# A change to a kernel

A Trainium2 kernel in Tile. Each change is traced through the code before it is run; then its result is given, and at the end why.

## The inputs

From the reference program:

~~~python
D_MODEL = 1024
BATCH = 1
SEQ = 2048
DEPTH = 1
HEAD_DIM = 64
RWKV_HEADS = 4
RWKV_N = 64
RWKV_W = RWKV_HEADS * RWKV_N
RWKV_DECAY_RANK = 64
RWKV_AAA_RANK = 64
RWKV_GATE_RANK = 128
RWKV_LN_EPS = 64e-5
MLSTM_HEADS = 4
MLSTM_DV = 64
MLSTM_DK = 32
MLSTM_W = MLSTM_HEADS * MLSTM_DV
MLSTM_CONV = 4
MLSTM_CHUNK = 64
GATE_SOFTCAP = 15.0
SWA_Q_HEADS = 4
SWA_KV_HEADS = 2
SWA_WINDOW = 128
SWA_W = SWA_Q_HEADS * HEAD_DIM
SWA_KV_W = SWA_KV_HEADS * HEAD_DIM
FOX_HEADS = 4
FOX_W = FOX_HEADS * HEAD_DIM
ATTN_BLOCK = 128
REL_BUCKETS = 32
REL_MAX_DIST = 128
D_FF = 2816
FFN_CONV = 3
NORM_EPS = 1e-6
RWKV_SPLITS = (RWKV_W, RWKV_W, RWKV_W, RWKV_DECAY_RANK, RWKV_AAA_RANK, RWKV_GATE_RANK)
MLSTM_SPLITS = (2 * MLSTM_HEADS * MLSTM_DK, MLSTM_W, MLSTM_W, MLSTM_HEADS, MLSTM_HEADS)
SWA_SPLITS = (SWA_W, SWA_KV_W, SWA_KV_W)
FOX_SPLITS = (FOX_W, FOX_W, FOX_W, FOX_HEADS)
GROUP_SPLITS = (sum(RWKV_SPLITS), sum(MLSTM_SPLITS), sum(SWA_SPLITS), sum(FOX_SPLITS))
~~~

The reference program's inputs, by name, type and shape:

~~~text
x: float32 [1, 2048, 1024]
w_in: float32 [1, 1024, 3084]
w_out: float32 [1, 1024, 1024]
norm_mix_pre: float32 [1, 1024]
norm_mix_post: float32 [1, 1024]
norm_ffn_pre: float32 [1, 1024]
norm_ffn_post: float32 [1, 1024]
rwkv_mu: float32 [1, 1024]
rwkv_w0: float32 [1, 256]
rwkv_w_up: float32 [1, 64, 256]
rwkv_a0: float32 [1, 256]
rwkv_a_up: float32 [1, 64, 256]
rwkv_g_up: float32 [1, 128, 256]
rwkv_k_k: float32 [1, 256]
rwkv_k_a: float32 [1, 256]
rwkv_r_k: float32 [1, 4, 64]
rwkv_ln_w: float32 [1, 256]
rwkv_ln_b: float32 [1, 256]
mlstm_conv_w: float32 [1, 4, 256]
mlstm_conv_b: float32 [1, 256]
mlstm_b_i: float32 [1, 4]
mlstm_b_f: float32 [1, 4]
mlstm_norm: float32 [1, 256]
swa_sinks: float32 [1, 4]
fox_b_f: float32 [1, 4]
rel_bias: float32 [32, 4]
ffn_w_up: float32 [1, 1024, 5632]
ffn_conv_w: float32 [1, 3, 2816]
ffn_conv_b: float32 [1, 2816]
ffn_w_down: float32 [1, 2816, 1024]
~~~

## The kernel

This version passes the check below. Parts that the changes do not touch are left out, as marked.

~~~python
import math
from contextlib import ExitStack
import numpy as np
import concourse.bass as bass
import concourse.tile as tile
from concourse import mybir
F32 = mybir.dt.float32
F16 = mybir.dt.float16
BF16 = mybir.dt.bfloat16
F32R = mybir.dt.float32r
I32 = mybir.dt.int32
AF = mybir.ActivationFunctionType
# ... lines 13 to 17 left out
T, D, P, C, KT = 2048, 1024, 128, 512, 8
NC = T // C
NSUB = C // P
DFF, NF = 2816, 22
W = 256
# ... lines 23 to 118 left out
class Trunk:
# ... lines 120 to 123 left out
    def pool(self, ctx, name, bufs=1, space=None, side=None):
        kw = {} if space is None else {"space": space}
        if side is not None:
# ... lines 127 to 130 left out
    def setup(self):
# ... lines 132 to 163 left out
        by = lambda p, n: [[d.tile([p, C], F32, name=f"{n}{h}{c}") for c in range(NC)] for h in range(4)]
# ... lines 165 to 192 left out
    def split_w(self, pool, tag, srcs, n, ug, bufs=None):
        nc = self.nc
        kw = {} if bufs is None else {"bufs": bufs}
# ... lines 196 to 208 left out
        if ug is None:
# ... lines 210 to 241 left out
    def split_t(self, x, sc, h, out):
        nc = self.nc
        if sc is None:
# ... lines 245 to 251 left out
    def norm_u(self, pool, x, n, grow, U, i, h=None, bufs=1):
        nc = self.nc
        if h is None:
# ... lines 255 to 278 left out
    def stage1(self):
# ... lines 280 to 283 left out
        U = self.U = [up.tile([P, 2, KT, C], F16, name=f"U{c}") for c in range(NC)]
# ... lines 285 to 287 left out
        with ExitStack() as cx:
# ... lines 289 to 296 left out
            def unorm(c):
                self.small = sx
                for i in range(NSUB):
                    x, h = None, None
                    if c < NC - 1:
                        slot = lambda n, k: U[n].rearrange("p s k c -> p (s k c)")[:, k * 2 * D:(k + 1) * 2 * D]
                        x, h = (slot(3, i), slot(2, i)) if c < NC - 2 else (slot(3, i % 2), slot(3, 2 + i % 2))
# ... lines 304 to 313 left out
            for c in range(NC):
                if c < NC - 1:
# ... lines 316 to 321 left out
                if c == NC - 1:
# ... lines 323 to 364 left out
    def rwkv_mix(self, c, j, w, cy):
# ... lines 366 to 369 left out
        if self.carry is None:
# ... lines 371 to 393 left out
    def rwkv_unit(self, c, hp, half):
# ... lines 395 to 584 left out
        if self.ST[hp] is None:
# ... lines 586 to 619 left out
    def fillers(self, ctx):
# ... lines 621 to 629 left out
        def cm(j, fn, cs=range(NC), w=None):
# ... lines 631 to 636 left out
        def tm(srcs, n, fn, cs=range(NC), w=None):
            w = w or self.split_w(fb, "fv", srcs, n * KT, self.ug[:, 0:1], bufs=1)
            for c in cs:
                for i2 in range(2):
# ... lines 641 to 644 left out
                    t0 = c * NSUB + 2 * i2
# ... lines 646 to 649 left out
        def plain(dst, mul):
            def f(c, cs, ps, un):
                z = zs()
                if mul is None:
# ... lines 654 to 702 left out
            return f
        def vparts(dst, sc, pv, n, rs, un):
            z = fp.tile([P, 2, n // 64, 2, 64], F16, name="zp", tag="zs", bufs=4)
            v = pv[:, :, 0:n].rearrange("p i (h d) -> p i h d", d=64)
            for i in range(2):
                nc.scalar.activation(out=z[:, i, :, 0], in_=v[:, i], func=AF.Copy, scale=2.0 ** -20)
                nc.vector.scalar_tensor_tensor(out=z[:, i, :, 1], in0=v[:, i], scalar=2.0 ** -20, in1=z[:, i, :, 0], op0=ALU.mult, op1=ALU.subtract)
            nc.vector.tensor_scalar(out=sc, in0=un, scalar1=2.0 ** 20, scalar2=None, op0=ALU.mult)
            nc.sync.dma_start(out=rows(dst, rs), in_=z.rearrange("p i h n d -> p i (h n d)"))
        def vf(t0, rs, pv, un):
            vparts(self.vF, self.vsc[:, 1:2], pv, 256, rs, un)
        def vg(t0, rs, pv, un):
            vparts(self.vS, self.vsc[:, 0:1], pv, P, rs, un)
            nc.vector.scalar_tensor_tensor(out=self.gt12[:, t0:t0 + 2], in0=pv[:, :, P:P + 12], scalar=un, in1=self.pr["b12"].unsqueeze(1).to_broadcast([P, 2, 12]),
                                           op0=ALU.mult, op1=ALU.add)
        def vm(t0, rs, pv, un):
            for i in range(2):
                z = fp.tile([P, 324], F32, name="vm", tag="zs", bufs=4)
                z65 = z[:, 0:260].rearrange("p (h d) -> p h d", d=65)
                nc.gpsimd.memset(z65[:, :, 64:65], 1.0)
                nc.gpsimd.memset(z[:, 260:324], 0.0)
                nc.scalar.activation(out=z65[:, :, 0:64], in_=pv[:, i].rearrange("p (h d) -> p h d", h=4), func=AF.Copy, scale=un)
                nc.sync.dma_start(out=self.vM[(t0 + i) * P:(t0 + i + 1) * P], in_=z)
        def om(t0, rs, pv, un):
            nu = self.small.tile([P, 1], F32, name="nu")
            nc.vector.tensor_scalar(out=nu, in0=un, scalar1=-1.0, scalar2=None, op0=ALU.mult)
            z = zs()
            nc.scalar.activation(out=z, in_=pv.rearrange("p i n -> p (i n)"), func=AF.Exp, scale=nu)
            self.sigm(z)
            zv = z.rearrange("p (i n) -> p i n", i=2)
            nc.gpsimd.tensor_tensor(out=zv, in0=zv, in1=mnorm.unsqueeze(1).to_broadcast([P, 2, 256]), op=ALU.mult)
            nc.sync.dma_start(out=rows(self.oM, rs), in_=zv)
        A = self.A
        two = lambda a: [x for x in a.rearrange("p (a b) -> a p b", a=2)]
        pieces = lambda a, m: [a[:, i * (a.shape[1] // m):(i + 1) * (a.shape[1] // m)] for i in range(m)]
        tm(pieces(A["w_vg"], 2), 140, vg)
        sf = self.small
        self.gates(cm_)
        self.small = sf
        for n in range(3):
            cm(10 + n, plain(self.zS[n], 0.125 if n < 2 else None))
        with ExitStack() as cs:
            self.swa_setup(cs)
            for c in range(NC):
                self.swa_chunk(c)
            self.small = sf
            tm(pieces(A["w_tm"][0], 2), 256, vm)
            cm(8, conv(0))
            tm(pieces(A["w_tm"][1], 2), 256, om)
            cm(9, conv(1))
            self.o_weights(fb)
        self.mlstm_setup(cm_)
        self.mlstm()
        self.small = sf
        tm(pieces(A["w_tm"][2], 2), 256, vf)
        self.cm_ = cm_
        def heads(n):
            self.small = sf
            cm(15 + n, fk(n))
            cm(13 + n, fq(n))
        heads(0)
        self.fill_heads = heads
    def stage2(self):
        with ExitStack() as co:
            self.cr_.close()
            keep = self.pool(self.ctx, "keep_n")
            self.sn = self.pool(self.ctx, "small_n", bufs=4)
            with ExitStack() as ck:
                self.fk = self.pool(ck, "fk")
                items = [(h, c) for c, hs in ((0, (0, 1)), (1, (0, 1)), (0, (2, 3)), (1, (2, 3)), (2, range(4)), (3, range(4))) for h in hs]
                self.fox_pools(ck, 6, 4, 6)
                self.fox_setup()
                self.fox_items = iter(items)
                self.fox(3, True)
                self.fill_heads(1)
                self.twice = False
                self.cm_.close()
                self.cf.close()
                self.cu.close()
                self.psfs.append(self.pool(ck, "ps_a1", bufs=2, space=PSUM))
# ... lines 783 to 794 stand in the diff
            self.sd = keep.tile([P, 2], F32, name="sd")
            self.sf = keep.tile([P, NC, 2], F32, name="sf")
            u2b = self.pool(self.cb, "u2b")
# ... lines 798 to 804 stand in the diff
        e = pool.tile(list(x.shape), F32, name=name + "e")
        nc.vector.scalar_tensor_tensor(out=e, in0=x, scalar=-1.0, in1=x, op0=ALU.mult, op1=ALU.min)
        nc.scalar.activation(out=e, in_=e, func=AF.Exp)
        nc.scalar.activation(out=e, in_=e, func=AF.Ln, bias=1.0)
        ll = pool.tile(list(x.shape), F32, name=name)
        nc.vector.scalar_tensor_tensor(out=ll, in0=x, scalar=0.0, in1=e, op0=ALU.min, op1=ALU.subtract)
        return ll
    def gates_f(self, kp, psp):
        nc = self.nc
        N = 64
        cst = kp.tile([N, P + 64], F32, name="fcst")
        lo, _ = _COFF["ltri"]
        nc.sync.dma_start(out=cst[:, P:], in_=self.A["cst"][0:N, _CGR["G"][0] + lo:_CGR["G"][0] + lo + 64])
        nc.vector.memset(cst[:, 0:P], 1.0)
        lx = self.logsig(kp, self.gt12[:, :, 8:12], "lx")
        L = kp.tile([P, 4, 16], F32, name="fL")
        nc.vector.tensor_copy(out=L, in_=lx.rearrange("p i h -> p h i"))
        ps = psp.tile([P, C], F32, name="psf", tag="psx")
        nc.tensor.transpose(ps[0:N, 0:P], L.rearrange("p h i -> p (h i)"), self.ident)
        x = kp.tile([N, 2, P], F32, name="fx")
        nc.vector.tensor_copy(out=x[:, 0], in_=ps[0:N, 0:P])
        nc.vector.tensor_tensor_scan(x[:, 1], cst[:, 0:P], x[:, 0], 0.0, ALU.mult, ALU.add)
        xb = x[:, 1]
        ps = psp.tile([P, C], F32, name="psf", tag="psx")
        nc.tensor.matmul(ps[0:N, 0:1], lhsT=cst[:, P:], rhs=xb[:, P - 1:P], start=True, stop=True)
        mp = kp.tile([N, 1], F32, name="fmp")
        nc.vector.tensor_copy(out=mp, in_=ps[0:N, 0:1])
        nc.vector.tensor_scalar(out=xb, in0=xb, scalar1=mp, scalar2=None, op0=ALU.add)
        xh = kp.tile([N, 2, P], F32R, name="fxh")
        nc.vector.tensor_copy(out=xh[:, 0], in_=xb)
        nc.vector.tensor_tensor(out=xh[:, 1], in0=xb, in1=xh[:, 0].bitcast(F32), op=ALU.subtract)
        mo = kp.tile([2, C], F32, name="mone")
        nc.vector.memset(mo, -1.0)
        for h in range(4):
            for c in range(NC):
                nc.scalar.dma_start(out=self.kB[h][c][64:66], in_=mo)
        for n in range(2):
            for h in range(4):
                for c in range(NC):
                    i = 16 * h + NSUB * c
                    nc.sync.dma_start(out=self.kB[h][c][66 + n].rearrange("(i t) -> i t", t=P), in_=xh[i:i + NSUB, n].bitcast(F32))
    def gates_m(self, kp, tp, psp):
        nc = self.nc
        self.consts(kp, "M")
        self.consts(tp, "G")
        g = self.gt12
        N = 64
        e = tp.tile([P, 16, 8], F32, name="ge")
        nc.scalar.activation(out=e, in_=g[:, :, 0:8], func=AF.Exp, scale=2.0 / 15.0)
        nc.vector.tensor_scalar(out=e, in0=e, scalar1=1.0, scalar2=None, op0=ALU.add)
        nc.vector.reciprocal(out=e, in_=e)
        nc.vector.tensor_scalar(out=e, in0=e, scalar1=-30.0, scalar2=15.0, op0=ALU.mult, op1=ALU.add)
        lf = self.logsig(tp, e[:, :, 4:8], "lf")
        L3 = tp.tile([P, 2, 4, 16], F32, name="L3")
        for n, s in enumerate((e[:, :, 0:4], lf)):
            nc.vector.tensor_copy(out=L3[:, n], in_=s.rearrange("p i h -> p h i"))
        ps = psp.tile([P, C], F32, name="psm", tag="psx")
        for n in range(2):
            nc.tensor.transpose(ps[0:N, n * P:(n + 1) * P], L3[:, n].rearrange("p h i -> p (h i)"), self.ident)
        LG = tp.tile([N, 2, P], F32, name="LG")
        nc.scalar.copy(out=LG.rearrange("p n t -> p (n t)"), in_=ps[0:N, 0:2 * P])
        one = tp.tile([N, P], F32, name="one")
        nc.vector.memset(one, 1.0)
        LI, LF = LG[:, 0], LG[:, 1]
        b = tp.tile([N, P], F32, name="gb")
        nc.vector.tensor_tensor_scan(b, one, LF, 0.0, ALU.mult, ALU.add)
        m = tp.tile([N, P], F32, name="gmx")
        nc.vector.tensor_tensor_scan(m, LF, LI, NEG, ALU.add, ALU.max)
        ps = psp.tile([P, C], F32, name="psm", tag="psx")
        nc.tensor.transpose(ps[0:1, 0:N], b[:, P - 1:P], self.ident[0:N, 0:N])
        nc.tensor.transpose(ps[0:1, N:2 * N], m[:, P - 1:P], self.ident[0:N, 0:N])
        r = tp.tile([1, 4, N], F32, name="gr")
        nc.vector.tensor_copy(out=r[:, 0:2].rearrange("p a n -> p (a n)"), in_=ps[0:1, 0:2 * N])
        for h in range(4):
            sl = slice(16 * h, 16 * h + 16)
            nc.vector.tensor_tensor_scan(r[:, 2, sl], r[:, 0, sl], r[:, 1, sl], 0.0, ALU.add, ALU.max)
        nc.vector.memset(r[:, 3], 0.0)
        h16 = lambda t: t.rearrange("p (h i) -> p h i", h=4)
        nc.vector.tensor_copy(out=h16(r[:, 3])[:, :, 1:16], in_=h16(r[:, 2])[:, :, 0:15])
        ps = psp.tile([P, C], F32, name="psm", tag="psx")
# ... lines 885 to 930 left out
    def mlstm(self):
        f = self.mlstm_front(0)
        for t in range(NC * NSUB):
            g = self.mlstm_front(t + 1) if t + 1 < NC * NSUB else None
# ... lines 935 to 1023 left out
    def swa_chunk(self, c):
        nc, wk, pss, small = self.nc, self.sw, self.psx, self.ss
        def front(i):
            t = c * NSUB + i
# ... lines 1028 to 1076 left out
        def back(i, PT, sm, sv):
# ... lines 1078 to 1089 left out
            t = c * NSUB + i
            nc.sync.dma_start(out=self.y[t * P:(t + 1) * P, 512:768], in_=yo.rearrange("p h d -> p (h d)"))
        f = front(0)
        for i in range(NSUB):
            g = front(i + 1) if i + 1 < NSUB else None
# ... lines 1095 to 1102 left out
    def fox_setup(self):
# ... lines 1104 to 1112 left out
        self.V2 = self.fk.tile([P, NC * NSUB, 4, 129], F16, name="FV")
        nc.gpsimd.memset(self.V2[:, :, :, 128:129], 1.0)
        for c in range(NC):
            cs, ts = slice(c * C, (c + 1) * C), slice(c * NSUB, (c + 1) * NSUB)
            for h in range(4):
                nc.scalar.dma_start(out=self.V2[:, ts, h, 0:128], in_=self.vF[cs, h * P:(h + 1) * P].rearrange("(i p) d -> p i d", p=P))
# ... lines 1119 to 1141 left out
    def fox_front(self, hp, c):
        nc, small = self.nc, self.sf
        qa, qb, K = self.ops = self.fox_load(hp, c)
        mx = small.tile([P, NSUB, 4], F32, name="fmx", bufs=3)
        for i in range(NSUB):
            isl = slice(i * P, (i + 1) * P)
            for b in range(c + 1):
# ... lines 1149 to 1155 left out
                if b < c or i < NSUB - 1:
                    yield
        mr = small.tile([P, 2, NSUB], F32R, name="fmr", bufs=3)
        if c > 0:
            mn = small.tile([P, NSUB], F32, name="fmn", bufs=3)
# ... lines 1161 to 1166 left out
        for i in range(NSUB):
            nc.tensor.matmul(ps[64:66, i * P:(i + 1) * P], lhsT=mr[:, :, i].bitcast(F32), rhs=self.ident, start=True, stop=True)
        nc.scalar.copy(out=qb[64:66], in_=ps[64:66])
        yield
    def fox_back(self, hp, c, ops):
        nc, wk, small = self.nc, self.fw, self.sf
        qa, qb, K = ops
        po = [self.pso.tile([P, C], F32, name="pso") for n in range(2)]
        hs = {}
        ns, lag = 4 * (c + 1), 2
        def num(s):
            b, ks = s // NSUB, slice(s % NSUB * P, s % NSUB * P + P)
            o = max(0, s - 4 * c) * P
            ps = self.fox_bank()
            nc.tensor.matmul(ps[:, o:], lhsT=K[b][0][:, ks], rhs=qa[:, o:], start=True, stop=False)
            nc.tensor.matmul(ps[:, o:], lhsT=K[b][1][:, ks], rhs=qb[:, o:], start=False, stop=b < c)
            if b == c:
                nc.tensor.matmul(ps[:, o:o + P], lhsT=self.fmask[:, 0], rhs=self.fmask[:, 1], start=False, stop=True)
            e = wk.tile([P, C], F32, name="fP", bufs=self.fbufs[1])
            nc.scalar.activation(out=e[:, o:], in_=ps[:, o:], func=AF.Exp, scale=-1.0, bias=self.ln2k)
            h = hs[s] = wk.tile([P, 2, C], F16, name="fhl", bufs=self.fbufs[2])
            nc.scalar.copy(out=h[:, 0, o:], in_=e[:, o:])
            eng = nc.gpsimd if s % 3 == 1 else nc.vector
            eng.tensor_tensor(out=h[:, 1, o:], in0=e[:, o:], in1=h[:, 0, o:], op=ALU.subtract)
        def pv(s):
            h = hs.pop(s)
            for i in range(max(0, s - 4 * c), NSUB):
                for n in range(2):
                    nc.tensor.matmul(po[i // 2][:, i % 2 * 129:i % 2 * 129 + 129], lhsT=h[:, n, i * P:(i + 1) * P], rhs=self.V2[:, s, hp],
                                     start=s == 0 and n == 0 and i % 2 == 0, stop=s == 4 * c + i and n == 1 and i % 2 == 1)
            for m in range(2):
                if s == 4 * c + 2 * m + 1:
                    out(m)
        def out(m):
            v = po[m][:, 0:258].rearrange("p (i d) -> p i d", i=2)
            rd = small.tile([P, 2], F32, name="frd", bufs=4)
            nc.vector.reciprocal(out=rd.unsqueeze(2), in_=v[:, :, 128:129])
            nc.vector.tensor_scalar(out=rd, in0=rd, scalar1=self.vsc[:, 1:2], scalar2=None, op0=ALU.mult)
            yo = wk.tile([P, 2, 64], F32, name="yfox", bufs=4)
            nc.scalar.copy(out=yo, in_=v[:, :, 0:64])
            nc.vector.tensor_tensor(out=yo, in0=v[:, :, 64:128], in1=yo, op=ALU.add)
            nc.vector.tensor_tensor(out=yo, in0=yo, in1=rd.unsqueeze(2).to_broadcast([P, 2, 64]), op=ALU.mult)
            r = c * C + m * W
            self.mark = nc.scalar.dma_start(out=self.y[r:r + W, 768 + hp * 64:768 + hp * 64 + 64].rearrange("(i p) d -> p i d", p=P), in_=yo)
        for s in range(ns + lag):
            if s < ns:
                num(s)
            if s >= lag:
                pv(s - lag)
            yield
    def fox(self, n, first=False):
        if first:
            self.item = next(self.fox_items)
            for _ in self.fox_front(*self.item):
                pass
        for _ in range(n):
            it, self.item = self.item, next(self.fox_items, None)
            back = self.fox_back(*it, self.ops)
            front, due = None, 0.0
            if self.item is not None:
                front, ratio = self.fox_front(*self.item), (self.item[1] + 1) / (it[1] + 0.75)
            for _ in back:
                due += ratio if front is not None else 0.0
                while front is not None and due >= 1.0:
                    due -= 1.0
                    if next(front, self) is self:
                        front = None
            for _ in front or ():
                pass
    def o_setup(self, ctx):
        nc = self.nc
        self.U2 = [self.u2p.tile([P, 2, KT, C], F16, name=f"V{c}") for c in range(NC - 1)] + [None]
        self.so = self.small = self.pool(ctx, "small_o", bufs=2, side="right")
        wp = self.pool(ctx, "wo", side="right")
        self.pso2 = self.pool(ctx, "ps_g", bufs=2, space=PSUM, side="right")
        self.row(wp, "post1")
        self.grow2 = self.gain_row(wp, 1)
        self.Wo = []
        for n in range(2):
            t = wp.tile([P, 2, KT, C], F16, name=f"Wo{n}")
            with self.tc.issue_after(self.mark.ins):
                for k in range(KT):
# ... lines 1249 to 1258 stand in the diff
        for n in range(2):
            a = self.A["w_o"][n].rearrange("p (a b) -> a p b", a=8)
            m = self.small.tile([P, 9], F32, name="wm9")
            for i in range(8):
                st = sp.tile([P, C], F32, name="wso")
                nc.sync.dma_start(out=st, in_=a[i])
                nc.vector.tensor_reduce(out=m[:, i:i + 1], in_=st, axis=AX.X, op=ALU.max, apply_absolute_value=True)
            nc.vector.tensor_reduce(out=m[:, 8:9], in_=m[:, 0:8], axis=AX.X, op=ALU.max)
            mm = self.small.tile([P, 1], F32, name="wmm")
            nc.gpsimd.partition_all_reduce(mm, m[:, 8:9], P, RMAX)
            un, sc = self.pow2(mm, 14)
            nc.vector.tensor_copy(out=self.uo[:, n:n + 1], in_=un)
            nc.vector.tensor_copy(out=self.uo[:, 2 + n:3 + n], in_=sc)
            for i in range(8):
                st = sp.tile([P, C], F32, name="wso")
                nc.sync.dma_start(out=st, in_=a[i])
                h = sp.tile([P, 2, C], F16, name="hl_wo")
                nc.scalar.activation(out=h[:, 0], in_=st, func=AF.Copy, scale=self.uo[:, 2 + n:3 + n])
                nc.vector.scalar_tensor_tensor(out=h[:, 1], in0=st, scalar=self.uo[:, 2 + n:3 + n], in1=h[:, 0], op0=ALU.mult, op1=ALU.subtract)
                nc.sync.dma_start(out=self.wO[n, :, :, i], in_=h)
    def o_front(self, t):
        nc, wk, small = self.nc, self.ow, self.so
        self.small = small
        y = wk.tile([P, D], F32, name="y", bufs=2)
        nc.sync.dma_start(out=y, in_=self.y[t * P:(t + 1) * P])
        m = small.tile([P, 1], F32, name="ym")
        nc.vector.tensor_reduce(out=m, in_=y, axis=AX.X, op=ALU.max, apply_absolute_value=True)
        un, sc = self.pow2(m, 14)
        yt = wk.tile([P, 2, KT, P], F16, name="yt", bufs=2)
        self.split_t(y, sc, wk.tile([P, 2, D], F16, name="hl", tag="hl", bufs=2), yt)
        t1 = small.tile([P, 4], F32, name="ot1", bufs=3)
        for n in range(2):
            nc.vector.tensor_tensor(out=t1[:, n:n + 1], in0=self.Wo[n][2], in1=un, op=ALU.mult)
        return yt, t1
    def o_back(self, t, f, nt):
        nc, wk, small = self.nc, self.ow, self.so
        yt, t1 = f
        r = slice(t * P, (t + 1) * P)
        x = wk.tile([P, D], F32, name="xr")
        nc.scalar.dma_start(out=x, in_=self.A["x"][r])
        o = wk.tile([P, D], F32, name="o", bufs=1)
        ss = small.tile([P, 3], F32, name="oss")
        for n in range(2):
            ns = slice(n * C, (n + 1) * C)
            ps = self.pso2.tile([P, C], F32, name="psg2")
            for m in range(0, C, 256):
                self.gemm_tm(ps[:, m:m + 256], (yt[:, 0], yt[:, 1]), slice(0, P), self.Wo[n], m, 256)
            nc.scalar.activation(out=o[:, ns], in_=ps, func=AF.Copy, scale=t1[:, n:n + 1])
            nc.scalar.activation(out=ps, in_=o[:, ns], func=AF.Square, accum_out=ss[:, n:n + 1])
        nxt = None if nt is None else self.o_front(nt)
        nc.vector.tensor_tensor(out=ss[:, 2:3], in0=ss[:, 0:1], in1=ss[:, 1:2], op=ALU.add)
        self.rsqrt(t1[:, 2:3], ss[:, 2:3], 1.0 / D, EPS)
        nc.vector.scalar_tensor_tensor(out=o, in0=o, scalar=t1[:, 2:3], in1=self.pr["post1"], op0=ALU.mult, op1=ALU.mult)
        nc.gpsimd.tensor_tensor(out=x, in0=x, in1=o, op=ALU.add)
        nc.scalar.dma_start(out=self.x2[r], in_=x)
        self.norm_u(wk, x, 1, self.grow2, self.U2[t // NSUB], t % NSUB, bufs=2)
        return nxt
    def combine(self, p, buf, T):
        nc = self.nc
        B = [self.U2[2 * p + c][:, :, 4 * k:4 * k + 4] for c in range(2) for k in range(2)]
        for k in range(4):
            for t in range(0, C, W):
                ts = slice(t, t + W)
                x = buf(2 * k + t // W)
                for n, o in enumerate((0, 2, 1, 3)):
                    nc.gpsimd.tensor_tensor(out=x[:, o], in0=B[n][:, 0, k, ts], in1=B[n][:, 1, k, ts], op=ALU.add)
                for o, a, b in ((0, 1, 0), (1, 3, 1), (3, 3, 0), (2, 2, 3)):
                    nc.vector.tensor_tensor(out=x[:, o], in0=x[:, a], in1=x[:, b], op=ALU.subtract)
                nc.scalar.copy(out=T[:, :, 0, k, ts], in_=x)
                nc.vector.tensor_tensor(out=T[:, :, 1, k, ts], in0=x, in1=T[:, :, 0, k, ts], op=ALU.subtract)
    def stage_n(self):
        nc = self.nc
        self.fD = self.dram.tile([NF, P, T], F32, name="fD")
        with ExitStack() as ctx:
            self.small = self.sn
            self.raw = self.pool(ctx, "raw_n", bufs=1)
            self.wp = self.pool(ctx, "w_n", bufs=2)
            self.wk = self.pool(ctx, "wk_n", bufs=2)
            self.psw = self.pool(ctx, "ps_w", bufs=2, space=PSUM)
            tp = self.pool(ctx, "t1_n", side="right")
            W = {}
# ... lines 1340 to 1380 left out
    def up_split(self, w, mark):
# ... lines 1382 to 1384 left out
        with ExitStack() as c:
            if mark is not None:
# ... lines 1387 to 1389 left out
        W = self.wp.tile([P, 2, 7, C], F16, name="Wup")
# ... lines 1391 to 1461 left out
    def ffn_down(self):
        nc = self.nc
        with ExitStack() as ctx:
# ... lines 1465 to 1475 left out
            def weights(j):
                r = early[0] if j < 3 else st.tile([P, D], F32, name="wdr", bufs=3)
                nc.scalar.dma_start(out=r, in_=self.A["w_dn"][j])
                W = Wd[j]
# ... lines 1480 to 1493 left out
            def out(c, i, ps):
# ... lines 1495 to 1506 left out
                (nc.vector if c == NC - 1 and i == NSUB - 1 else nc.gpsimd).tensor_tensor(out=x, in0=x, in1=o, op=ALU.add)
                nc.sync.dma_start(out=self.out[r], in_=x)
            bank = lambda: ps_.tile([P, C], F32, name="psd")
            ps = [[bank() for n in range(2)] for i in range(NSUB)]
            for j in range(NF):
# ... lines 1512 to 1515 left out
                for i in range(NSUB):
# ... lines 1517 to 1520 left out
            for c in range(1, NC):
                F = [values(c, j) for j in range(NF)]
                for i in range(NSUB):
# ... lines 1524 to 1549 left out
~~~

## The check

Each version is built for the chip and then run in the instruction-level simulator with its race detector on. The run must end, and the outputs must be finite and agree with the reference within bounds. A version can fail by a data race, a semaphore race, a deadlock, NaN or inf, wrong values, a read of memory that it has not written, or a refusal by the build. The simulator fills memory that was never written with NaN and refuses most reads of bytes that still belong to an earlier tile. Tile gives a tile its slot at its first write; tiles of one tag take their slots in the order in which the code first writes them, while other ready work may be reordered; a deadlock over slots is found when the kernel is built.

## Change 1, to the kernel above

~~~diff
--- before.py
+++ after.py
@@ -783,12 +783,9 @@
                 self.u2p = self.pool(self.c2, "u2", side="right")
                 self.o_setup(co)
                 self.fox(3)
-                self.o_tiles(0)
-                self.fox(2)
-                self.o_tiles(1)
-                self.fox(4)
-                self.o_tiles(2)
-                self.fox(4)
+                for n, t in ((1, ((0,),)), (1, ((1,),)), (1, ((2,), 2)), (1, ((3, 4),)), (1, ((5,),)), (1, ((6,),)), (1, ((7,), 7)), (1, ((8, 9),)), (1, ((10,), 10))):
+                    self.o_tiles(*t)
+                    self.fox(n)
             self.row(keep, "post2")
             self.mF = keep.tile([P, NC, NF], F32, name="mF")
             self.mD = keep.tile([P, NF], F32, name="mD")
@@ -798,7 +795,7 @@
             self.U2[NC - 1] = u2b.tile([P, 2, KT, C], F16, name="V3")
             self.Tc = [u2b.tile([P, 4, 2, 4, C], F16, name="T0")]
             self.tails = {}
-            self.o_tiles(NC - 1)
+            self.o_tiles(range(11, 16), 15)
             self.combine(0, lambda n: self.ow.tile([P, 4, W], F32, name="xs"), self.Tc[0])
     def logsig(self, pool, x, name):
         nc = self.nc
@@ -1249,10 +1246,12 @@
                     nc.sync.dma_start(out=t[:, :, k], in_=self.wO[n, :, :, k])
             self.Wo.append((t[:, 0], t[:, 1], self.uo[:, n:n + 1]))
         self.ow = self.pool(ctx, "ow", bufs=1, side="right")
-    def o_tiles(self, c):
-        of = self.o_front(c * NSUB)
-        for t in range(c * NSUB, (c + 1) * NSUB):
-            of = self.o_back(t, of, t + 1 if t + 1 < (c + 1) * NSUB else None)
+        self.of = None
+    def o_tiles(self, ts, last=None):
+        for t in ts:
+            if self.of is None:
+                self.of = self.o_front(t)
+            self.of = self.o_back(t, self.of, t + 1 if t != last else None)
     def o_weights(self, sp):
         nc = self.nc
         self.wO = self.dram.tile([2, P, 2, KT, C], F16, name="wO")
~~~

### Trace

1. Hunks, in diff order.
 - Hunk 1 (stage2): the sequence `o_tiles(0)`, `fox(2)`, `o_tiles(1)`, `fox(4)`, `o_tiles(2)`, `fox(4)` becomes a loop over nine pairs, each calling `self.o_tiles(*t)` and then `self.fox(n)`. It touches the order of writes to and reads from DRAM `self.y`, `self.U2[0..2]`, and the tags of the `ow` and `small_o` pools.
 - Hunk 2: `self.o_tiles(NC - 1)` becomes `self.o_tiles(range(11, 16), 15)`. It touches `U2[2]`, `U2[3]` and rows 1408 to 2047 of `y`.
 - Hunk 3: `self.of = None` is added at the end of `o_setup`. `o_tiles` takes a list of tiles and a `last`, and keeps the prefetched front in `self.of` between calls.

2. Signature and unpacking. `((0,),)` unpacks to `ts=(0,)`, `last=None`. `((2,), 2)` unpacks to `ts=(2,)`, `last=2`. `((3, 4),)` gives `ts=(3, 4)`. All nine are legal. `self.of` is set in `o_setup(co)`, which runs before the loop, so the first read finds None.

3. Fronts and backs by hand.
 - Tile 0: `self.of` is None, so `o_front(0)` runs, then `o_back(0, f, 1)`, which returns front 1.
 - Tile 1: uses front 1 and returns front 2.
 - Tile 2 with `last=2`: passes None and `self.of` becomes None.
 - Tiles 3, 4: front 3, back 3 (front 4), back 4 (front 5).
 - Tiles 5 and 6 follow in the same way, leaving front 7. Tile 7 with `last=7` ends in None.
 - Tiles 8, 9: front 8, back 8, back 9 (front 10). Tile 10 ends in None.
 - `range(11, 16)`: front 11 up to back 15, which passes None.
 Tiles 0 to 15 each get one front and one back, and no front is paired with another tile's back.

4. Which fox items precede each front? The items in order are (0,0), (1,0), (0,1), (1,1), (2,0), (3,0), (2,1), (3,1), then heads 0 to 3 of c=2, then heads 0 to 3 of c=3: 2+2+2+2+4+4 = 16, numbered 0 to 15. `fox(3, True)` runs the backs of items 0 to 2, and the `fox(3)` after `o_setup` runs 3 to 5. All heads of c=0 are then done, so fronts 0 to 3 read finished rows 0 to 511.
 - Pair 1 runs item 6 and pair 2 runs item 7, which finishes c=1. Front 4 is issued in pair 4, after it.
 - Pairs 3 to 6 run items 8 to 11, which finishes c=2. Front 8 is issued in pair 8, after it.
 For tiles 0 to 10 the writes of `y` precede the reads in program order.

5. Do the remaining items finish before tiles 12 to 15? Pairs 7, 8 and 9 run items 12, 13 and 14. The loop has nine entries, every one with `n` equal to 1, so it runs nine items. The count is 3 + 3 + 9 = 15 backs. The old sequence gave 3 + 3 + 2 + 4 + 4 = 16, which equals the list. Item 15, (head 3, c=3), is left over.

6. Could item 15's back run elsewhere? On pair 9, `it, self.item = self.item, next(self.fox_items, None)` makes `it` item 14 and `self.item` item 15. `back = self.fox_back(*it, self.ops)` is the back of item 14. Only `fox_front` of item 15 is drained, by `for _ in front or ():`. That front loads operands and makes maxima; its printed lines issue no write to `y`. The write is in `out(m)` within `fox_back`. No further `fox` call stands in the new text, and `ck` closes after the loop. A seventeenth call in the old order would have unpacked None in `fox_back(*it, ...)`, so a hidden extra call does not fit the passing count either.

7. The missing bytes. For hp=3, c=3, `out(m)` would write `self.y[r:r + W, 768 + hp * 64:...]` with r = 1536 and 1792 and columns 960 to 1023. That is 512 rows by 64 columns. The other printed writer of `y`, `swa_chunk`, covers columns 512 to 767. Other fox heads cover 768 to 959. The writers of columns 0 to 511 are left out, but the column layout assigns 960 to 1023 to fox head 3. No printed line fills this block.

8. The first consumer. In `range(11, 16)`, tile 11 covers rows 1408 to 1535, chunk 2, which is complete. `o_back(11, ..., 12)` calls `o_front(12)`, whose `dma_start(out=y, in_=self.y[1536:1664])` reads all 1024 columns, 64 of them never written. The check states that never-written memory holds NaN. The DMA reads the NaN; if it went on into `y`, `tensor_reduce` with max, `pow2(m, 14)` and `split_t(y, sc, ...)` would consume it. `split_t` carries y into `yt`, the stationary operand of the GEMM that contracts over all 1024 columns. Every output column of rows 1536 to 2047 would then sum a NaN term, which would reach `x2`, `U2[3]` and the output.

9. Correction to a possible objection: might the block be zero or hold an earlier tile's data? The definition of `self.y` is left out. The stated fill is NaN, and nothing printed shows an earlier owner of those bytes, so the NaN reading stands.

10. Remaining places: slots. `yt` has `bufs=2` and `ot1` has `bufs=3`. At most one prefetched front is held across a `fox` call, and the next front is made inside the following back, so two `yt` are live at most, as in `of`/`nxt`. Fox writes no `yt` or `ot1`, so holding them over a fox call cannot form a slot cycle with fox tags.

11. Remaining places: names. `o_front` sets `self.small = self.so`, while `fox_front` and `fox_back` use `self.sf`. The reassignment of `self.sf` to a `keep` tile comes after the last `fox`, so alternation does not disturb it. `U2[t // NSUB]` for tile 11 is `U2[2]`, allocated in `o_setup`. `U2[3]` is set just before the last `o_tiles`, ahead of its first use at tile 12. `combine(0, ...)` reads only `U2[0]` and `U2[1]`, finished by tile 7.

12. Remaining places: ordering. New interleaving between fox's DMA writes on the scalar queue and `o_front`'s loads on the sync queue is a tracked dependency. The Trainium skill's DMA page says that a DMA reading what another wrote must wait on the first one's completion semaphore; Tile generates all semaphores, so no race arises from the regrouping. No new engine operand appears.

13. Weighing. The interleaving, pairing and slots close. One fault is certain on every schedule: only 15 of 16 fox items complete, so rows 1536 to 2047, columns 960 to 1023 of `y` are read unwritten. With the NaN fill, the forecast is a NaN on the way, first met at `o_front(12)`. The same event can be named as a read of never-written memory; the stated simulator behaviour, which fills such bytes with NaN, favours the NaN report.

Verdict before the run: it produces NaN or inf (chance of passing: 3 in 100).

### Result

The version produced NaN or inf.

~~~text
NonfiniteError: ybuf_92 has 8192 nan elements, 6.25%
~~~

## Trying a fix

Steps 5 and 8 found it. `ybuf_92` reports 8192 NaN elements at 6.25%, so 131072 in all: 128 rows by 1024 columns, with 64 columns unwritten. The repair must run the sixteenth `fox` item before `o_front(12)`; the last pair, ahead of the pools' close, is the place.

~~~diff
--- before.py
+++ after.py
@@ -784,5 +784,5 @@
                 self.o_setup(co)
                 self.fox(3)
-                for n, t in ((1, ((0,),)), (1, ((1,),)), (1, ((2,), 2)), (1, ((3, 4),)), (1, ((5,),)), (1, ((6,),)), (1, ((7,), 7)), (1, ((8, 9),)), (1, ((10,), 10))):
+                for n, t in ((1, ((0,),)), (1, ((1,),)), (1, ((2,), 2)), (1, ((3, 4),)), (1, ((5,),)), (1, ((6,),)), (1, ((7,), 7)), (1, ((8, 9),)), (2, ((10,), 10))):
                     self.o_tiles(*t)
                     self.fox(n)
~~~

The counts become 3 + 3 + 8 + 2 = 16, so the back of (3, 3) writes rows 1536 to 2047 before tile 12 is loaded. The last call takes None from `next(self.fox_items, None)` and skips the front, as the old sequence did. No pool or tile size changes. The remaining risk is a fault in the new interleaving that the NaN hid, such as `self.small` being changed in a left-out line of `fox_load`; it looks small. Chance of passing: 91 in 100.

The patched version passed the check.

The run confirms that a tenth advance of `fox` in the loop is enough for this check, and that the new interleaving and the `self.of` hand-over pass beside it; neither was tested alone, and the patched version was not run on a chip. The patch cures the fault: the missing back now runs. It takes back nothing of the change: the nine pairs keep their order, and the last one runs one item more. The forecast's guess about `fox_load` rested on left-out lines; no fault showed there.

## Why change 1 failed

The rule that decides the case comes from the check's text: memory that was never written holds NaN. Tile orders a read after the writes that the code issues before it; it cannot supply a write that the code never issues. Before the change, the calls of `fox` drained all of `items` ahead of `o_tiles(NC - 1)`. By the code a chip would be harmed too (not run): head 3's result for these 512 rows is never stored, so the projection takes whatever DRAM held.

The trace in hindsight. The forecast was right. Step 5 decided it by its count of backs, and steps 7 and 8 placed the hole and its first read. Step 6 is wrong in a detail: the front of item 15 is advanced by `next(front, self)` inside the loop over `back`, and `for _ in front or ()` takes only what is left of it; its conclusion, that no back of item 15 runs, holds. Step 8's account of `split_t` and the matmul operand, and the spread into `x2` and `U2[3]`, rest partly on left-out lines, and the run stopped without showing them. Step 9's doubt whether the block held anything else is settled for the simulator by the NaN message. The slot and naming conclusions of steps 10 and 11 are supported by the patched version, which keeps those lines; that settles nothing about a chip.

To carry over. When a schedule is rewritten as a list that drives a shared iterator, sum the advances of the old and new sequences against the iterator's length, and check that the last item is consumed before its output is read.
